# A change to a kernel

A Trainium2 kernel in raw Bass. Each change is traced through the code before it is run; then its result is given, and at the end why.

## The inputs

From the reference program:

~~~python
D_MODEL = 1024
BATCH = 1
SEQ = 512
DEPTH = 2
DEC_BATCH = 8
DEC_SEQ = 1
PAST_LEN = 1024
PAGE_SIZE = 128
HEAD_DIM = 64
D_MIX = D_MODEL
SB_HEADS = D_MIX // (4 * HEAD_DIM)
RET_HEADS = D_MIX // (4 * HEAD_DIM)
NSA_HEADS = D_MIX // (2 * HEAD_DIM)
NSA_KV = NSA_HEADS // 4
NSA_REP = NSA_HEADS // NSA_KV
D_SB = SB_HEADS * HEAD_DIM
D_RET = RET_HEADS * HEAD_DIM
D_NSA = NSA_HEADS * HEAD_DIM
D_NSA_KV = NSA_KV * HEAD_DIM
D_FF = 4 * D_MODEL
ROPE_THETA = 500000.0
ROT_DIM = HEAD_DIM // 4
RET_THETA = 10000.0
RET_CHUNK = 128
Q_BLOCK = 128
BLK_CMP = 32
BLK_SEL = 64
TOP_N = 16
WINDOW = 512
FORCE_SCORE = 1.0e4
NEG = -1.0e30
EPS = 1e-6
kernel_name = 'hymba_style_sb_retention_nsa_decoder_step'
~~~

The reference program's inputs, by name, type and shape:

~~~text
x_prompt: float32 [1, 512, 1024]
x_sample: float32 [8, 1, 1024]
cache_sb_k: float32 [2, 80, 128, 4, 64]
cache_sb_v: float32 [2, 80, 128, 4, 64]
cache_cmp_k: float32 [2, 80, 128, 2, 64]
cache_cmp_v: float32 [2, 80, 128, 2, 64]
cache_slc_k: float32 [2, 80, 128, 2, 64]
cache_slc_v: float32 [2, 80, 128, 2, 64]
state_win_k: float32 [2, 8, 512, 2, 64]
state_win_v: float32 [2, 8, 512, 2, 64]
state_ret: float32 [2, 8, 4, 64, 64]
page_table: int32 [8, 8]
norm1_g: float32 [2, 1024]
w_in: float32 [2, 1024, 3096]
nsa_q_norm: float32 [2, 64]
nsa_k_norm: float32 [2, 3, 64]
cmp_pos_k: float32 [2, 32, 64]
cmp_pos_v: float32 [2, 32, 64]
cmp_w_k: float32 [2, 64, 64]
cmp_w_v: float32 [2, 64, 64]
w_out: float32 [2, 1024, 1024]
norm2_g: float32 [2, 1024]
w_up: float32 [2, 1024, 4096]
w_down: float32 [2, 4096, 1024]
~~~

## The kernel

This version passes the check below. Parts that the changes do not touch are left out, as marked.

~~~python
import math
from contextlib import ExitStack
import numpy as np
import concourse.bass as bass
from concourse import mybir
F32 = mybir.dt.float32
BF16 = mybir.dt.bfloat16
I32 = mybir.dt.int32
ALU = mybir.AluOpType
ACT = mybir.ActivationFunctionType
AXX = mybir.AxisListType.X
P = 128
D = 1024
KD = D // P
SEQ, NB, DEPTH = 512, 8, 2
PAST, PAGE, NPAGE = 1024, 128, 8
HD = 64
TILES = SEQ // P + 1
# ... lines 19 to 23 left out
N_IN = 3096
SB_Q, SB_K, SB_V = 0, 256, 512
R_Q, R_K, R_V, R_G = 768, 1024, 1280, 1536
N_Q, C_K, C_V, S_K, S_V, W_K, W_V, N_G = 1792, 2304, 2432, 2560, 2688, 2816, 2944, 3072
# ... lines 28 to 31 left out
IT_WIN, IT_KW, IT_K, IT_VW, IT_V, IT_MIX, N_ITEMS = 0, 6, 7, 15, 16, 24, 42
# ... lines 33 to 37 left out
CONST_COLS = [("ident", 128), ("neg_ones", 128), ("neg_suffix", 128), ("neg_later", 128), ("ret_mask", 128),
              ("cos_r", TILES * 32), ("sin_r", TILES * 32), ("cos_n", TILES * 8), ("sin_n", TILES * 8),
              ("decay", TILES * 8), ("gam_last", 4), ("gam_one", 2), ("blk_ind", 4), ("blk_ind32", 32), ("sub_row", 1), ("grp", 64),
# ... lines 41 to 47 left out
N_CONST = _at
N_KEEP = CONST_AT["sb_neg"][0]
# ... lines 50 to 56 stand in the diff
        s, w = CONST_AT[name]
        c[:, s:s + w] = np.asarray(a, np.float32).reshape(P, w)
# ... lines 59 to 85 left out
    put("sub_row", (i % 16)[:, None])
# ... lines 87 to 101 left out
def rows(t):
    return P if t < 4 else NB
def cols(t):
    return slice(t * P, t * P + rows(t))
class Decoder:
# ... lines 107 to 114 left out
        self.ring = sb("ring", [P, SLOTS, SLOT])
# ... lines 116 to 129 left out
        self.gates = sb("gates", [P, TILES, 24])
        self.pos8_k = sb("pos8_k", [P, 8, HD])
        self.pos8_v = sb("pos8_v", [P, 8, HD])
        self.mapped = self.pos8_k[:].rearrange("p i d -> p (i d)")
# ... lines 134 to 141 left out
        self.pages = sb("pages", [P, NB], I32)
        self.row_f = sb("row_f", [P, NB])
        self.row_0 = sb("row_0", [P, 1])
        self.row_i = sb("row_i", [P, NB], mybir.dt.uint32)
        self.ps = ctx.enter_context(nc.psum_tensor("ps", [P, 8, 512], F32))
        self.psf = self.ps[:].rearrange("p b n -> p (b n)")
        self.proj = self.big[:, 0:TILES * N_IN].rearrange("p (t n) -> p t n", n=N_IN)
# ... lines 149 to 151 left out
        self.ttf = self.tt[:].rearrange("p j t -> p (j t)")
# ... lines 153 to 159 left out
        self.small_ready = new("small_ready")
        self.gain_ready = new("norm1_gain_ready")
        self.tables_ready = new("tables_ready")
# ... lines 163 to 173 left out
    def sem(self, name):
        return self.free_sems.pop(0)
    def c(self, name):
        s, w = CONST_AT[name]
        return self.cst[:, s:s + w]
# ... lines 179 to 192 left out
    def slot(self, i):
        return self.ring[:, i % SLOTS, :]
    def issue_until(self, sp, l, last):
        while self.issued < min(last, N_ITEMS):
# ... lines 197 to 203 left out
            dst, a = self.slot(i), self.ins
# ... lines 205 to 226 left out
    def load_w_in(self, sp, i, lay, ready):
        c = CHUNKS[i]
        src = self.ins["w_in"][lay, :, c * 512:(c + 1) * 512].rearrange("o (k p) n -> p (o k) n", p=P)
        sp.dma_start(self.slot(i).rearrange("p (k n) -> p k n", k=KD), src).then_inc(ready, 16)
# ... lines 231 to 234 left out
    def gather(self, pool, i):
# ... lines 236 to 239 left out
        for kind, (cache, off, w) in enumerate((("sb", 0, 256), ("slc", 2048, 128))):
            src = self.ins[f"cache_{cache}_{kv}"].rearrange("l n (s i) h d -> (l n s) (i h d)", s=16)
            pool.indirect_dma_start(out=self.slot(i)[:, off:off + 8 * w], out_offset=None, in_=src,
# ... lines 243 to 250 stand in the diff
        pool.indirect_dma_start(out=self.cmp_buffer(i), out_offset=None, in_=src,
                                in_offset=bass.IndirectOffsetOnAxis(ap=self.row_i[:, b:b + 1], axis=0)
                                ).then_inc(self.cmp_gathered[i % CMP_BUFS], 16)
    def program(self):
        nc = self.nc
        self.n_pool = self.ins["cache_sb_k"].shape[1]
# ... lines 257 to 270 left out
    def setup(self):
        nc, a = self.nc, self.ins
        first, x_ready = self.sem("first_consts"), [self.sem(f"x{t}_ready") for t in range(TILES)]
# ... lines 274 to 276 left out
        turned_of = lambda t, j: self.ps[:, 2 * (t % 2) + j, :].rearrange("p (k n) -> p k n", k=4)[:, :, 0:rows(t)]
        with nc.Block(no_gpsimd_drain=True) as block:
            @block.sync
            def _(sp):
                sp.dma_start(self.cst[:, 0:N_FIRST], self.consts[:, 0:N_FIRST]).then_inc(first, 16)
# ... lines 282 to 285 left out
                sp.dma_start(self.cst[:, N_FIRST:N_KEEP], self.consts[:, N_FIRST:N_KEEP]).then_inc(self.tables_ready, 16)
# ... lines 287 to 289 left out
            def _(act):
                self.load_gain(act, bass.ds(0, 1))
                act.preload_act_table_set("natural_log_exp_and_others")
                for t in range(TILES):
                    act.wait_ge(x_turned, t + 1)
                    act.activation(self.x_fm[:, 0:4, cols(t)], turned_of(t, 0), ACT.Copy).then_inc(low, 1)
# ... lines 296 to 300 left out
            def _(dve):
# ... lines 302 to 315 left out
            def _(pe):
                pe.wait_ge(first, 16)
# ... lines 318 to 334 left out
    def finish(self):
# ... lines 336 to 338 left out
        with nc.Block(no_gpsimd_drain=True) as block:
            @block.tensor
            def _(pe):
                for t in range(TILES):
# ... lines 343 to 345 left out
                    for k in range(KD):
                        ins = pe.transpose(self.ps[0:rows(t), 2 * (t % 2) + k // 4, (k % 4) * P:(k % 4 + 1) * P],
# ... lines 348 to 350 left out
            def _(act):
                for t in range(TILES):
                    act.wait_ge(turned, t + 1)
                    act.activation(y[0:rows(t), t, 0:512], self.ps[0:rows(t), 2 * (t % 2), :], ACT.Copy
                                   ).then_inc(low, 1)
            @block.vector
            def _(dve):
                for t in range(TILES):
                    dve.wait_ge(turned, t + 1)
                    dve.tensor_copy(y[0:rows(t), t, 512:1024], self.ps[0:rows(t), 2 * (t % 2) + 1, :]
                                    ).then_inc(high, 1)
            @block.sync
            def _(sp):
                for t in range(TILES):
# ... lines 365 to 367 left out
                    sp.dma_start(dst, y[0:rows(t), t, :]).then_inc(stored, 16)
# ... lines 369 to 371 left out
        def link(instr):
            n[0] += 1
            instr.then_inc(chain, 1)
            eng.wait_ge(chain, n[0])
# ... lines 376 to 390 left out
    def project(self):
        nc, l, pj = self.nc, self.l, self.proj
        plain_mm, plain_copied = self.sem("proj_plain_mm"), self.sem("proj_plain_copied")
        m_a, m_b, m_c, m_e, m_f, m_g = (self.sem("pm_" + n) for n in ("p1", "p2", "p6", "p7", "p4", "p3"))
        n_1, n_2, n_3 = self.sem("pm_snap1"), self.sem("pm_snap2"), self.sem("pm_snap3")
        s_ready, t_ready = self.sem("pm_sums"), self.sem("pm_x_sums")
        e11, e21, e12, e22 = (self.sem("pm_" + n) for n in ("c11", "c21", "c12", "c22"))
        back_done, out_ready = self.sem("proj_turned_back"), self.sem("proj_out")
        tail_mm, tail_read = self.sem("proj_tail_mm"), self.sem("proj_tail_copied")
        turned, t_copied = self.sem("qk_turned"), self.sem("qk_copied")
# ... lines 401 to 414 stand in the diff
        n1_v, n1_rt, n1_tmp = (self.scr[:, i * TOK:(i + 1) * TOK] for i in range(3))
        stage = self.scr[:, 2880:3200]
        NP = 12
        halves = (slice(0, H), slice(H, TOK))
        h0, h1 = halves
        lo, hi, LO, HI = (lambda k: 2 * k), (lambda k: 2 * k + 1), slice(0, 8, 2), slice(1, 8, 2)
        four = lambda x: x.rearrange("p (k n) -> p k n", k=4)
        x_sum = [four(self.ttf[:, 2080:3120]), four(self.ttf[:, 3120:4160]),
# ... lines 423 to 430 left out
        for c in range(6):
            self.freed[c] = ((m_f, 2 * c + 1), (s_ready, 4 * (2 * c + 1))) if c + SLOTS <= IT_KW else ()
        def weights(p):
            return self.slot(p // 2).rearrange("p (k j h n) -> p k j h n", k=KD, j=2, h=2)[:, :, p % 2]
# ... lines 435 to 437 left out
        rsv = rs.rearrange("p (t h) -> p t h", t=TILES)
# ... lines 439 to 445 stand in the diff
        tk = [self.scr[:, 2464 + 48 * i:2512 + 48 * i] for i in range(4)]
        def kview(t, n):
            return pj[0:n, t, C_K:N_G].rearrange("p (c x) -> p c x", c=3)[:, :, 0:P].rearrange(
                "p c (g d) -> p c g d", g=2)
        with nc.Block(no_gpsimd_drain=True) as block:
            @block.sync
            def _(sp):
# ... lines 453 to 457 left out
                sp.wait_ge(self.small_ready, self.n_small)
            @block.tensor
            def _(pe):
                ident = self.c("ident")
                n_turns = 0
                def turn_qk():
                    nonlocal n_turns
                    t, second = divmod(n_turns, 2)
                    n = rows(t)
                    pe.wait_ge(c_map_copied, 2)
# ... lines 468 to 477 left out
                def turn_ret(t):
                    n = rows(t)
# ... lines 480 to 486 left out
                def turn_back(u):
# ... lines 488 to 500 left out
                    for t in range(4 if only_sample(u) else 0, TILES):
# ... lines 502 to 509 stand in the diff
                        if i == NB:
                            pe.wait_ge(c_pool_copied, 1)
                        at = P + 32 * (i % NB)
                        pe.matmul(self.ps[:, 7, at:at + 32], c_sum[i % 8], self.c("blk_ind32"), start=True, stop=True,
                                  skip_group_check=True).then_inc(c_pooled, 1)
# ... lines 515 to 526 left out
                def p4_p3(p):
# ... lines 528 to 532 left out
                    ins.then_inc(m_f, 1)
                    pe.wait_ge(e22, p)
                    pe.wait_ge(s_ready, 4 * p)
# ... lines 536 to 549 left out
                for p in range(1, NP):
# ... lines 551 to 558 left out
                    if p in QK_TURNS:
                        turn_qk()
                    p2(p)
                    if p in QK_TURNS:
                        turn_qk()
                    if p == TAIL_AT + 1:
                        pe.wait_ge(tail_read, 1)
                        pe.transpose(self.ps[:, 7, 384:512], tail_fm, ident).then_inc(tail_mm, 1)
                    if p == MAP_AT:
                        pe.wait_ge(c_pool_copied, 2)
                        pe.matmul(self.ps[:, 7, P:3 * P], self.phi_k[:], c_pl[:, 0:256], start=True, stop=True,
                                  skip_group_check=True).then_inc(c_mapped, 1)
                    if p >= 2:
# ... lines 572 to 579 stand in the diff
                        pe.wait_ge(t_ready, 4)
                    for k in range(4):
# ... lines 582 to 590 left out
                    if p in QK_TURNS:
# ... lines 592 to 595 left out
                                        skip_group_check=True)
                    ins.then_inc(m_e, 1)
# ... lines 598 to 605 stand in the diff
                            ins = pe.matmul(self.ps[:, 7, P + half * P:2 * P + half * P],
                                            c_pl[:, 256 + half * P:256 + (half + 1) * P], self.phi_v[:], start=True, stop=True,
                                            skip_group_check=True)
                        ins.then_inc(c_mapped, 1)
                    if p == TAIL_AT:
                        pe.wait_ge(self.small_ready, self.n_small)
# ... lines 612 to 629 left out
            def _(act):
                n_turns = 0
                def copy_qk():
                    nonlocal n_turns
                    t, second = divmod(n_turns, 2)
                    n = rows(t)
                    act.wait_ge(turned, n_turns + 1)
                    src = self.ps[:, 7, P:4 * P].rearrange("p (j n) -> p j n", j=3)[:, :, 0:n]
                    if second:
                        act.activation(self.tt[:, T_NQ + 3, cols(t)], src[:, 0, :], ACT.Copy, scale=HD ** -0.5)
                        act.activation(self.tt[:, T_SK:T_SK + 2, cols(t)], src[:, 1:3, :], ACT.Copy).then_inc(t_copied, 1)
                    else:
                        act.activation(self.tt[:, T_NQ:T_NQ + 3, cols(t)], src, ACT.Copy, scale=HD ** -0.5
                                       ).then_inc(t_copied, 1)
                    n_turns += 1
                def copy_ret(t):
                    n = rows(t)
                    act.wait_ge(turned, 2 * TILES + t + 1)
                    src = self.ps[:, 2 * (t % 2), :].rearrange("p (j n) -> p j n", j=4)[:, :, 0:n]
                    act.activation(self.tt[:, T_RQ:T_RQ + 4, cols(t)], src, ACT.Copy).then_inc(t_copied, 1)
# ... lines 650 to 655 stand in the diff
                        if (c == 3 and f >= 2) or (c == 4 and f < 2):
                            r0 = 2 * (f % 2)
                            dst = pj[0:n, tiles, N_Q + r0 * P:N_Q + (r0 + 2) * P].rearrange(
                                "p t (r g d) -> p t r g d", r=2, g=2)[:, :, :, g, :]
                            src = src.rearrange("p t (r d) -> p t r d", r=2)
                        else:
                            c0 = {3: R_G, 4: C_K - 2 * P}.get(c, c * 512) + f * P
                            dst = pj[0:n, tiles, c0:c0 + P]
                        ins = act.activation(dst, src, ACT.Copy)
                    ins.then_inc(out_ready, 1)
                def snap(p, summed, u, h, done):
                    act.wait_ge(summed, p)
                    act.activation(fm(u)[:, h], bank(p, 0), ACT.Copy, scale=q_scale(p)).then_inc(done, 1)
                def head_squares(t):
                    n = rows(t)
                    if t >= 2:
                        act.wait_ge(sq_summed, t - 1)
# ... lines 673 to 685 stand in the diff
                    act.activation(n1_rt[:, hx], n1_v[:, hx], ACT.Ln).then_inc(n1_root, 1)
                    act.wait_ge(n1_root, 2 * x + 1)
                    act.activation(n1_rt[:, hx], n1_rt[:, hx], ACT.Exp, scale=-0.5).then_inc(n1_root, 1)
                for x in range(2):
                    act.wait_ge(plain_mm, x + 1)
                    act.activation(fm(x).rearrange("p (x n) -> p x n", x=2), self.ps[:, 2 * x:2 * x + 2, 0:H], ACT.Copy
                                   ).then_inc(plain_copied, 1)
                for p in range(1, NP + 1):
# ... lines 694 to 697 left out
                    if p == NORM_AT:
                        act.wait_ge(var_ready, 1)
                        act.activation(rs, ms, ACT.Ln).then_inc(root, 1)
                        act.wait_ge(root, 1)
                        act.activation(rs, rs, ACT.Exp, scale=-0.5).then_inc(root, 1)
                    if p in QK_TURNS:
                        copy_qk()
                        copy_qk()
                    if p == MAP_AT:
                        act.wait_ge(c_mapped, 1)
                        act.activation(self.mapped[:, 0:256], self.ps[:, 7, P:3 * P], ACT.Copy).then_inc(c_map_copied, 1)
                    if p >= 2:
                        act.wait_ge(m_f, p - 1)
                        act.activation(fm(2 * p - 1)[:, h0], bank(p - 1, 0), ACT.Copy, scale=q_scale(p - 1)).then_inc(e21, 1)
                    if p in QK_TURNS:
                        copy_qk()
                    if p == TAIL_AT + 1:
                        act.wait_ge(tail_mm, 2)
                        act.activation(pj[:, 0:4, N_G:N_IN],
                                       self.ps[:, 7, 384:512].rearrange("p (t n) -> p t n", t=4)[:, :, 0:24], ACT.Copy
                                       ).then_inc(tail_read, 1)
                        act.wait_ge(tail_read, 2)
                    if p == SQUARES_AT:
# ... lines 721 to 729 stand in the diff
                        copy_ret(0)
                        copy_ret(1)
                    take_back(2 * p - 2)
                    if p in QK_TURNS:
                        copy_qk()
                    if p == SQUARES_AT:
                        head_squares(2)
                    if p < NP:
# ... lines 738 to 746 stand in the diff
                    if p == TAIL_AT:
                        act.wait_ge(tail_mm, 1)
# ... lines 749 to 764 stand in the diff
            def _(dve):
                link = self.linker(dve, "proj_dve_chain")
# ... lines 767 to 776 left out
                for x in range(2):
# ... lines 778 to 783 left out
                    dve.wait_ge(n1_r, x + 1)
                    for k in range(KD):
# ... lines 786 to 798 stand in the diff
                        self.wait_item(dve, p // 2)
                    if p >= 2:
                        dve.wait_ge(m_e, p - 1)
                    dve.tensor_tensor(w_sum[0], w[:, LO, 1, :], w[:, HI, 1, :], ALU.add).then_inc(s_ready, 1)
                    dve.tensor_tensor(w_sum[2], w[:, LO, 0, :], w[:, LO, 1, :], ALU.subtract).then_inc(s_ready, 1)
                    dve.wait_ge(s_ready, 4 * p - 3)
                    dve.tensor_tensor(w_sum[1], w_sum[0], w[:, LO, 0, :], ALU.subtract).then_inc(s_ready, 1)
                def sum_4(p):
                    if p >= 2:
                        dve.wait_ge(m_g, p - 1)
                    dve.wait_ge(s_ready, 4 * p - 1)
                    dve.tensor_tensor(w_sum[3], weights(p)[:, HI, 0, :], w_sum[1], ALU.subtract).then_inc(s_ready, 1)
                def combine(p, u, h, x, done):
                    out, scale = fm(u)[:, h], q_scale(p)
                    if scale == 1.0:
                        dve.tensor_tensor(out, out, bank(p, x), ALU.add).then_inc(done, 1)
# ... lines 815 to 822 stand in the diff
                        dve.tensor_reduce(c_sum[i % 8], self.cmp_buffer(i).rearrange("p (i n) -> p n i", i=8), AXX, ALU.add
                                          ).then_inc(c_summed, 1)
                def head_sums():
                    for t in range(TILES):
                        n = rows(t)
                        dve.wait_ge(sq_made, t + 1)
                        dve.tensor_reduce(msv[0:n, t, 0:8], sq_q[t % 2][0:n], AXX, ALU.add)
                        dve.tensor_reduce(msv[0:n, t, 8:14], sq_k[t % 2][0:n], AXX, ALU.add).then_inc(sq_summed, 1)
                    dve.wait_ge(sq_summed, TILES)
# ... lines 832 to 837 left out
                def queries(t):
                    n = rows(t)
                    q = pj[0:n, t, N_Q:N_Q + 512].rearrange("p (h d) -> p h d", d=HD)
                    link(dve.tensor_tensor(q, q, rsv[0:n, t, 0:8].unsqueeze(2).broadcast_to([n, 8, HD]), ALU.mult))
                    link(dve.tensor_tensor(q, q, self.gq[0:n].unsqueeze(1).broadcast_to([n, 8, HD]), ALU.mult))
                    self.rope(dve, link, q, 8, cosn[0:n, t, :].unsqueeze(1).broadcast_to([n, 8, 8]),
# ... lines 844 to 856 stand in the diff
                    x = pj[0:n, t, R_Q:R_V].rearrange("p (h d) -> p h d", d=HD)
                    self.rope(dve, link, x, 32, cosr[0:n, t, :].unsqueeze(1).broadcast_to([n, 8, 32]),
                              sinr[0:n, t, :].unsqueeze(1).broadcast_to([n, 8, 32]),
                              [q[0:n].rearrange("p (h d) -> p h d", h=8) for q in t_ret], [n, 8])
                    dve.tensor_copy(self.spare[0:n, 1152 + t:1153 + t], self.c("sub_row")[0:n]).then_inc(roped, 1)
# ... lines 862 to 865 left out
                dve.tensor_tensor(x_sum[1], x[:, HI, h1], x_sum[0], ALU.subtract).then_inc(t_ready, 1)
                sums_123(1)
# ... lines 868 to 873 stand in the diff
                        dve.wait_ge(n_1, p)
                        combine(p, 2 * p, h0, 1, e11)
# ... lines 876 to 880 left out
                    if p == 1:
                        dve.tensor_copy(self.ident_b[:], self.c("ident"))
# ... lines 883 to 915 stand in the diff
                dec = self.c("decay").rearrange("p (t x) -> p t x", t=TILES)
                cosn = self.c("cos_n").rearrange("p (t x) -> p t x", t=TILES)
                sinn = self.c("sin_n").rearrange("p (t x) -> p t x", t=TILES)
                pool.wait_ge(rows_ready, 1)
                for i in range(CMP_BUFS):
                    self.gather_cmp(pool, i)
                pool.wait_ge(self.small_ready, self.n_small)
                for i in range(C_ITEMS):
                    pool.wait_ge(self.cmp_gathered[i % CMP_BUFS], 16 * (i // CMP_BUFS + 1))
# ... lines 925 to 928 left out
                    if i >= 1 and i - 1 + CMP_BUFS < C_ITEMS:
                        pool.wait_ge(c_summed, i)
                        self.gather_cmp(pool, i - 1 + CMP_BUFS)
                pool.wait_ge(rs_ready, 1)
                pool.wait_ge(self.tables_ready, 16)
                for t in range(TILES):
                    n = rows(t)
# ... lines 936 to 945 left out
                for t in range(TILES):
                    n = rows(t)
                    pool.wait_ge(roped, t + 1)
# ... lines 949 to 959 stand in the diff
                 (stage, self.consts[:, N_KEEP:N_CONST]),
# ... lines 961 to 963 left out
        loads += [(self.pages[16 * j:16 * (j + 1), :],
# ... lines 965 to 975 left out
        with self.nc.allow_non_contiguous_dma("small gains"):
            for dst, src in loads:
                sp.dma_start(dst, src).then_inc(self.small_ready, 16)
        self.n_small = 16 * len(loads)
# ... lines 980 to 983 left out
    def store_heads(self, sp):
        o, l, pj = self.outs, self.l, self.proj
# ... lines 986 to 995 left out
    def stick_breaking_and_retention(self):
        nc, pj, o, a = self.nc, self.proj, self.outs, self.ins
        lay = bass.ds(self.l, 1)
        kv_mm, kv_read, st_ready = (self.sem(s) for s in ("ret_kv_mm", "ret_kv_summed", "ret_state"))
        s_ready, masked, pv_done, o_taken = (self.sem(s) for s in ("ret_inner", "ret_masked", "ret_pv", "ret_out_read"))
# ... lines 1001 to 1007 left out
        weighted, pooled, p_copied, mapped = (self.sem(s) for s in ("cp_weighted", "cp_pooled", "cp_copied",
# ... lines 1009 to 1011 left out
        slot = self.slot(IT_K + 1)
# ... lines 1013 to 1037 left out
        with nc.Block(no_gpsimd_drain=True) as block:
            @block.tensor
            def _(pe):
# ... lines 1041 to 1059 left out
                def ret_scores(h):
# ... lines 1061 to 1066 left out
                    ins.then_inc(s_ready, 1)
# ... lines 1068 to 1121 left out
                pe.matmul(self.ps[0:16, 6, P:2 * P], pl[:, 16:32], self.phi_v[:], start=True, stop=True,
                          skip_group_check=True).then_inc(mapped, 1)
# ... lines 1124 to 1157 left out
            def _(act):
                def softplus(h):
# ... lines 1160 to 1163 left out
                    act.activation(e, e, ACT.Exp, scale=-1.0).then_inc(e_ready, 1)
                    act.wait_ge(e_ready, h + 1)
                    act.activation(e, e, ACT.Ln, bias=1.0).then_inc(ln_ready, 1)
                def weights(h):
                    l = lbuf[h % 2]
                    act.wait_ge(log_ready, h + 1)
                    act.activation(l, l, ACT.Exp).then_inc(w_ready, 1)
                def copy_turned(h):
                    act.wait_ge(w_turned, h + 1)
                    act.activation(ebuf[h % 2], sb_z[h % 2], ACT.Copy).then_inc(wt_copied, 1)
                def take_sb_output(x):
                    act.wait_ge(sb_done, 2 * x + 2)
                    act.activation(pj[:, 2 * x:2 * x + 2, SB_Q:SB_Q + 256],
                                   self.ps[:, 6, :].rearrange("p (a n) -> p a n", a=2), ACT.Copy).then_inc(sb_o_read, 1)
# ... lines 1178 to 1191 left out
                act.activation(r, var, ACT.Ln).then_inc(root, 1)
                act.wait_ge(root, 1)
                act.activation(r, r, ACT.Exp, scale=-0.5).then_inc(root, 1)
                act.wait_ge(s_var_ready, 1)
                act.activation(s_r, s_var, ACT.Ln).then_inc(s_root, 1)
                act.wait_ge(s_root, 1)
                act.activation(s_r, s_r, ACT.Exp, scale=-0.5).then_inc(s_root, 1)
                take_sb_output(1)
            @block.vector
            def _(dve):
# ... lines 1202 to 1217 left out
                def mask_inner(h):
                    dve.wait_ge(s_ready, h + 1)
# ... lines 1220 to 1251 left out
                dve.wait_ge(mapped, 1)
# ... lines 1253 to 1313 left out
            def _(sp):
# ... lines 1315 to 1317 left out
                sp.dma_start(s_g, self.gates[0:NB, 4, :]).then_inc(v_stored, 16)
# ... lines 1319 to 1350 left out
            def _(pool):
# ... lines 1352 to 1369 left out
    def sparse_attention(self):
        nc, l = self.nc, self.l
        prompt, sample = self.prompt_sparse(), self.sample_cached()
        def in_turn(eng, name):
            a, b = prompt[name](eng), sample[name](eng)
            step, live = 0, [a, b]
# ... lines 1376 to 1381 left out
        with nc.Block(no_gpsimd_drain=True) as block:
            @block.sync
            def _(sp):
# ... lines 1385 to 1390 left out
            def _(pe):
                in_turn(pe, "pe")
            @block.scalar
            def _(act):
                in_turn(act, "act")
            @block.vector
            def _(dve):
                in_turn(dve, "dve")
            @block.gpsimd
            def _(pool):
                for _ in sample["pool"](pool):
                    pass
    def prompt_sparse(self):
        pj = self.proj
# ... lines 1405 to 1426 left out
        slot = lambda u, g: (2 * u + g) % 4
# ... lines 1428 to 1451 left out
        def turn(pe, w, g):
            qt, br, _ = pairs[w]
# ... lines 1454 to 1498 left out
        def act_steps(act):
            def exp(u, g):
# ... lines 1501 to 1509 left out
                if br == 0:
                    act.activation(pr[:, 0:P], pr[:, 0:P], ACT.Exp).then_inc(exp_done, 2)
                else:
                    act.activation(pr[:, 0:nk], bank(u, g)[:, 0:nk], ACT.Exp, bias=nmax[slot(u, g)],
                                   accum_out=rsum[:, slot(u, g):slot(u, g) + 1]).then_inc(exp_done, 1)
            def scale(w, g):
# ... lines 1516 to 1521 left out
                act.activation(pr, pr, ACT.Copy, scale=rcp[:, k:k + 1]).then_inc(normed, 1)
            def copy(w, g):
# ... lines 1524 to 1530 left out
                if br == 0:
                    act.activation(ptc[n % 2], turn_bank(0)[:, 0:P], ACT.Copy).then_inc(copied, 2)
# ... lines 1533 to 1604 left out
    def sample_cached(self):
        pj, ident = self.proj, self.c("ident")
        sem = self.sem
# ... lines 1608 to 1674 left out
        def pe_steps(pe):
# ... lines 1676 to 1760 left out
            for step in range(2 * NB):
# ... lines 1762 to 1764 left out
                last = step == 2 * NB - 1
# ... lines 1766 to 1785 left out
        def copy_keys(eng, u):
# ... lines 1787 to 1791 left out
            else:
                eng.activation(kt[1], self.ps[:, 7, :], ACT.Copy).then_inc(copied[1], 1)
# ... lines 1794 to 1911 left out
        def act_steps(act):
# ... lines 1913 to 1921 left out
            act.activation(esb, esb, ACT.Exp, scale=-1.0).then_inc(e_r, 1)
            yield
            act.wait_ge(e_r, 1)
            act.activation(esb, esb, ACT.Ln, bias=1.0).then_inc(ln_r, 1)
            act.wait_ge(cmax, 1)
            act.activation(pcmp, pcmp, ACT.Exp, bias=sm(1), accum_out=sm(5)).then_inc(cexp, 1)
            yield
            act.wait_ge(w_max, 1)
            act.activation(pwin, pwin, ACT.Exp, bias=sm(3), accum_out=sm(11)).then_inc(w_exp, 1)
            yield
            act.wait_ge(s_max, 1)
            act.activation(pslc, pslc, ACT.Exp, bias=sm(9), accum_out=sm(14)).then_inc(s_exp, 1)
# ... lines 1934 to 1936 left out
            act.activation(sb_fill, z.rearrange("p (i b h) -> p b i h", i=8, b=NB), ACT.Exp).then_inc(w_r, 1)
# ... lines 1938 to 1974 left out
    def mix_and_mlp(self):
        nc, l, pj = self.nc, self.l, self.proj
        sem = self.sem
        turned, t_copied, s_placed = sem("op_turned"), sem("op_copied"), sem("op_sample_placed")
        m_a, m_b, m_c, m_e, m_f, m_g = (sem("mx_" + n) for n in ("p1", "p2", "p6", "p7", "p4", "p3"))
        n_1, n_2, n_3 = sem("mx_snap1"), sem("mx_snap2"), sem("mx_snap3")
        s_ready, e11, e21, e12, e22 = (sem("mx_" + n) for n in ("sums", "c11", "c21", "c12", "c22"))
# ... lines 1982 to 1992 left out
        for item in range(IT_MIX, N_ITEMS):
            last = 2 * (item - IT_MIX) + 2
# ... lines 1995 to 2015 left out
        def moving(u):
            kind, q, _ = units[u]
# ... lines 2018 to 2024 left out
        with nc.Block(no_gpsimd_drain=True) as block:
            @block.sync
            def _(sp):
# ... lines 2028 to 2043 left out
            def _(pe):
# ... lines 2045 to 2083 left out
                def p4_p3(u):
# ... lines 2085 to 2089 left out
                    ins.then_inc(m_f, 1)
                    pe.wait_ge(e22, u + 1)
                    pe.wait_ge(s_ready, 4 * u + 4)
# ... lines 2093 to 2096 left out
                for u in range(N + 1):
# ... lines 2098 to 2111 left out
                    if u < N:
# ... lines 2113 to 2118 left out
                        pe.wait_ge(s_ready, 4 * u + 3)
# ... lines 2120 to 2152 left out
            def _(pool):
# ... lines 2154 to 2200 left out
            def _(act):
                for x in range(2):
                    act.activation(self.xtv[:, x, 0:SEQ].rearrange("p (a n) -> p a n", a=2),
                                   pj[:, 2 * x:2 * x + 2, SB_Q:SB_Q + 256], ACT.Copy).then_inc(t_copied, 1)
                for t in range(4):
                    act.wait_ge(turned, t + 1)
                    act.activation(self.xtv[:, 2:4, cols(t)], self.ps[:, t, 0:256].rearrange("p (k n) -> p k n", k=2),
                                   ACT.Copy).then_inc(t_copied, 1)
# ... lines 2209 to 2212 left out
                def snap(u, j, summed, taken, done):
# ... lines 2214 to 2218 left out
                    act.activation(tmp(u, j), bank(u, 0), ACT.Copy).then_inc(done, 1)
                def square(u, j, f, h, made, n):
                    kind, q, i = units[u]
                    act.wait_ge(made, n)
                    act.activation(hid[q % 2][:, f, h], tmp(u, j), ACT.Square, scale=0.5).then_inc(hid_done, 1)
                for u in range(N + 1):
                    if u < N and u != 4:
                        snap(u, 0, m_a, p11, n_1)
                    if u == 5:
                        act.wait_ge(var_ready, 1)
                        act.activation(root_t, var, ACT.Ln).then_inc(root, 1)
                        act.wait_ge(root, 1)
                        act.activation(root_t, root_t, ACT.Exp, scale=-0.5).then_inc(root, 1)
                    if u < N and u != 4:
                        snap(u, 1, m_c, p12, n_2)
                    if u >= 1:
# ... lines 2235 to 2242 left out
                        if kind == "out":
# ... lines 2244 to 2249 left out
                            act.activation(xg[:, hi(i), :], self.x_fm[:, hi(i), :], ACT.Copy,
                                           scale=self.g2[:, hi(i):hi(i) + 1]).then_inc(gained, 1)
# ... lines 2252 to 2275 left out
            def _(dve):
                link = self.linker(dve, "mx_dve_chain")
                def weight_sums(u):
# ... lines 2279 to 2283 left out
                    dve.tensor_tensor(s[:, 0], w[:, LO, 1, :], w[:, HI, 1, :], ALU.add).then_inc(s_ready, 1)
                    dve.tensor_tensor(s[:, 2], w[:, LO, 0, :], w[:, LO, 1, :], ALU.subtract).then_inc(s_ready, 1)
                    dve.wait_ge(s_ready, 4 * u + 1)
                    dve.tensor_tensor(s[:, 1], s[:, 0], w[:, LO, 0, :], ALU.subtract).then_inc(s_ready, 1)
                    dve.wait_ge(s_ready, 4 * u + 3)
                    dve.tensor_tensor(s[:, 3], w[:, HI, 0, :], s[:, 1], ALU.subtract).then_inc(s_ready, 1)
# ... lines 2290 to 2306 left out
                for u in range(N + 1):
# ... lines 2308 to 2322 left out
                    if u >= 1:
                        w = u - 1
                        kind, q, i = units[w]
                        if kind == "up":
                            dve.wait_ge(e11, w + 1)
                            gated(w, 0, tmp(w, 0), r0)
                            dve.wait_ge(m_f, w + 1)
# ... lines 2330 to 2333 left out
                        else:
                            dve.wait_ge(m_f, w + 1)
# ... lines 2336 to 2396 left out
~~~

## The check

Each version is built for the chip and then run in the instruction-level simulator with its race detector on. The run must end, and the outputs must be finite and agree with the reference within bounds. A version can fail by a data race, a semaphore race, a deadlock, NaN or inf, wrong values, a read of memory that it has not written, or a refusal by the build. The simulator fills memory that was never written with NaN and refuses most reads of bytes that still belong to an earlier tile.

## Change 1, to the kernel above

~~~diff
--- before.py
+++ after.py
@@ -50,7 +50,7 @@
 N_FIRST = CONST_AT["neg_suffix"][0]
 SEMS_EVEN, SEMS_ODD = 80, 50
 VALUES_FROM = 34
-CMP_BUFS = 4
+CMP_BUFS = 3
 def shape_constants():
     c = np.zeros((P, N_CONST), np.float32)
     def put(name, a):
@@ -243,8 +243,8 @@
                                     in_offset=bass.IndirectOffsetOnAxis(ap=self.row_i[:, b:b + 1], axis=0)
                                     ).then_inc(self.gathered[i % SLOTS][kind], 16)
     def cmp_buffer(self, i):
-        x = i % CMP_BUFS
-        return self.proj[:, 4, 0:1024] if x == 3 else self.ttf[:, 4160 + 1024 * x:5184 + 1024 * x]
+        at = (4160, 5184, 6208)[i % CMP_BUFS]
+        return self.ttf[:, at:at + 1024]
     def gather_cmp(self, pool, i):
         kv, b = divmod(i, NB)
         src = self.ins[f"cache_cmp_{'kv'[kv]}"].rearrange("l n (s i) h d -> (l n s) (i h d)", s=16)
@@ -401,14 +401,16 @@
         ret_ready, q_ready, k_ready = self.sem("ret_roped"), self.sem("nsa_q_ready"), self.sem("nsa_k_ready")
         exps, var_ready, root, rs_ready = (self.sem(s) for s in ("gate_exp", "head_var", "head_root", "head_rstd"))
         sq_made, sq_summed = self.sem("head_squares"), self.sem("head_sums")
-        gate_made, roped = self.sem("ret_gate_made"), self.sem("ret_turned")
+        gate_log, gate_made, roped = self.sem("gate_log"), self.sem("gate_made"), self.sem("ret_turned")
         n1_var, n1_root, n1_r, xn_ready = self.sem("n1_var"), self.sem("n1_root"), self.sem("n1_r"), self.sem("n1_x")
         gain_halved = self.sem("n1_gain")
         rows_ready, c_weighted, c_summed, c_pooled, c_pool_copied, c_mapped, c_map_copied = (
             self.sem(s) for s in ("gather_rows", "cmp_weighted", "cmp_summed", "cmp_pooled", "cmp_pool_copied",
                                   "cmp_mapped", "cmp_map_copied"))
-        C_ITEMS, SUM_FROM, POOL_FROM, MAP_AT = 2 * NB, 3, 4, 8
-        TAIL_AT, SQUARES_AT, NORM_AT, GATES_AT, QK_TURNS = 2, 7, 8, 10, (10, 11)
+        C_ITEMS, MAP_AT = 2 * NB, 9
+        sums_at = {3: (0, 3), 4: (3, 6), 5: (6, 9), 6: (9, 12), 7: (12, 16)}
+        pool_at = {4: (0, 2, 3), 5: (3, 5, 6), 6: (6, 8, 9), 7: (9, 11, 12), 8: (12, 14, 16)}
+        TAIL_AT, SQUARES_AT, NORM_AT, GATES_AT, QK_TURNS = 2, 8, 9, 10, (10, 11)
         c_sum = [self.spare[:, P * x:P * (x + 1)] for x in range(8)]
         c_pl = pj[:, 4, 1024:1536]
         H = TOK // 2
@@ -439,7 +441,7 @@
         tmp70 = self.scr[:, 2656:2726]
         sq_q = [pj[:, 2 * x, 1024:1536].rearrange("p (h d) -> p h d", d=HD) for x in range(2)]
         sq_k = [pj[:, 2 * x + 1, 1024:1408].rearrange("p (h d) -> p h d", d=HD) for x in range(2)]
-        e_rg = [self.slot(4)[:, 256 * t:256 * (t + 1)] for t in range(TILES)]
+        e_rg = self.slot(4)[:, 0:256 * TILES].rearrange("p (t n) -> p t n", t=TILES)
         tq = [self.scr[:, 2080 + 64 * i:2144 + 64 * i] for i in range(4)]
         t_ret = [self.spare[:, 256 * i:256 * (i + 1)] for i in range(4)]
         tail_fm = self.scr[:, 2336:2336 + P]
@@ -502,8 +504,8 @@
                         dst = self.ps[:, 3, t * P:(t + 1) * P] if t < 4 else sample_bank(u)
                         ins = pe.transpose(dst, fm(u)[:, cols(t)], ident)
                     ins.then_inc(back_done, 1)
-                def pool_keys(n, step):
-                    for i in range(4 * n + 2 * step, 4 * n + 2 * step + 2):
+                def pool_keys(first, last):
+                    for i in range(first, last):
                         pe.wait_ge(c_summed, i + 1)
                         if i == 0:
                             pe.wait_ge(tail_read, 2)
@@ -572,8 +574,8 @@
                         p4_p3(p - 1)
                     if p in QK_TURNS:
                         turn_qk()
-                    if POOL_FROM <= p < POOL_FROM + 4:
-                        pool_keys(p - POOL_FROM, 0)
+                    if p in pool_at:
+                        pool_keys(*pool_at[p][0:2])
                     pe.wait_ge(n_1, p)
                     pe.wait_ge(s_ready, 4 * p - 1)
                     if p == 1:
@@ -598,8 +600,8 @@
                     turn_back(2 * p - 1)
                     if p in QK_TURNS:
                         turn_qk()
-                    if POOL_FROM <= p < POOL_FROM + 4:
-                        pool_keys(p - POOL_FROM, 1)
+                    if p in pool_at:
+                        pool_keys(*pool_at[p][1:3])
                     if p == MAP_AT:
                         pe.wait_ge(c_map_copied, 1)
                         for half in range(2):
@@ -650,6 +652,8 @@
                 def take_back(u):
                     c, f = place(u)
                     act.wait_ge(back_done, u + 1)
+                    if u == 16:
+                        act.wait_ge(sq_summed, TILES)
                     for n, tiles, src in ((P, slice(0, 4), self.ps[:, 3, :]), (NB, slice(4, 5), sample_bank(u)))[only_sample(u):]:
                         src = src.rearrange("p (t n) -> p t n", n=P)
                         g = {3: 0, 4: 1}.get(c)
@@ -673,13 +677,25 @@
                     act.activation(sq_q[t % 2][0:n], pj[0:n, t, N_Q:N_Q + 512].rearrange("p (h d) -> p h d", d=HD), ACT.Square)
                     act.activation(sq_k[t % 2][0:n].rearrange("p (c g) d -> p c g d", c=3), kview(t, n), ACT.Square
                                    ).then_inc(sq_made, 1)
-                def gate_exps(t):
-                    n = rows(t)
-                    if t == 0:
-                        act.wait_ge(m_f, 9)
-                        act.wait_ge(s_ready, 36)
-                    act.activation(self.gates[0:n, t, :], pj[0:n, t, N_G:N_IN], ACT.Exp, scale=-1.0)
-                    act.activation(e_rg[t][0:n], pj[0:n, t, R_G:R_G + 256], ACT.Exp, scale=-1.0).then_inc(exps, 1)
+                def take_pooled(n):
+                    act.wait_ge(c_pooled, NB * (n + 1))
+                    act.activation(c_pl[:, 256 * n:256 * (n + 1)], self.ps[:, 7, P:3 * P], ACT.Copy
+                                   ).then_inc(c_pool_copied, 1)
+                gate_parts = ((self.gates[:, 0:4, :], pj[:, 0:4, N_G:N_IN]), (self.gates[0:NB, 4, :], pj[0:NB, 4, N_G:N_IN]),
+                              (e_rg[:, 0:4, :], pj[:, 0:4, R_G:R_G + 256]), (e_rg[0:NB, 4, :], pj[0:NB, 4, R_G:R_G + 256]))
+                def gate_exps():
+                    act.wait_ge(m_f, 9)
+                    act.wait_ge(s_ready, 36)
+                    for e, x in gate_parts:
+                        act.activation(e, x, ACT.Exp, scale=-1.0).then_inc(exps, 1)
+                def gate_logs():
+                    act.wait_ge(exps, 4)
+                    for e, _ in gate_parts:
+                        act.activation(e, e, ACT.Ln, bias=1.0).then_inc(gate_log, 1)
+                def gate_values():
+                    act.wait_ge(gate_log, 4)
+                    for e, _ in gate_parts:
+                        act.activation(e, e, ACT.Exp, scale=-1.0).then_inc(gate_made, 1)
                 for x in range(2):
                     hx = slice(x * H, (x + 1) * H)
                     act.wait_ge(n1_var, x + 1)
@@ -721,9 +737,8 @@
                         act.wait_ge(out_ready, 12)
                         head_squares(0)
                         head_squares(1)
-                    if p == MAP_AT + 1:
-                        act.wait_ge(c_mapped, 2)
-                        act.activation(self.mapped[:, 256:512], self.ps[:, 7, P:3 * P], ACT.Copy).then_inc(c_map_copied, 1)
+                    if p == 6:
+                        take_pooled(0)
                     if p < NP:
                         snap(p, m_c, 2 * p, h1, n_2)
                     if p == NP:
@@ -738,9 +753,6 @@
                         snap(p, m_e, 2 * p + 1, h1, n_3)
                     if p == SQUARES_AT:
                         head_squares(3)
-                    if p == GATES_AT:
-                        gate_exps(0)
-                        gate_exps(1)
                     take_back(2 * p - 1)
                     if p in QK_TURNS:
                         copy_qk()
@@ -749,16 +761,18 @@
                         act.activation(tail_fm, self.ps[:, 7, P:2 * P], ACT.Copy)
                         act.activation(pj[0:NB, 4, N_G:N_IN], self.ps[0:NB, 7, 2 * P:2 * P + 24], ACT.Copy
                                        ).then_inc(tail_read, 1)
-                    if p in (POOL_FROM + 1, POOL_FROM + 3):
-                        n = (p - POOL_FROM) // 2
-                        act.wait_ge(c_pooled, NB * (n + 1))
-                        act.activation(c_pl[:, 256 * n:256 * (n + 1)], self.ps[:, 7, P:3 * P], ACT.Copy
-                                       ).then_inc(c_pool_copied, 1)
+                    if p == 8:
+                        take_pooled(1)
+                    if p == MAP_AT:
+                        act.wait_ge(c_mapped, 2)
+                        act.activation(self.mapped[:, 256:512], self.ps[:, 7, P:3 * P], ACT.Copy).then_inc(c_map_copied, 1)
                     if p == SQUARES_AT:
                         head_squares(4)
                     if p == GATES_AT:
-                        for t in range(2, TILES):
-                            gate_exps(t)
+                        gate_exps()
+                    if p == GATES_AT + 1:
+                        gate_logs()
+                        gate_values()
                 for t in range(2, TILES):
                     copy_ret(t)
             @block.vector
@@ -786,13 +800,6 @@
                         dve.scalar_tensor_tensor(out=self.xtv[:, k, hx], in0=self.x_fm[:, k, hx],
                                                  scalar=self.g1[:, k:k + 1], in1=n1_rt[:, hx], op0=ALU.mult, op1=ALU.mult
                                                  ).then_inc(xn_ready, 1)
-                dve.wait_ge(self.tables_ready, 16)
-                dve.wait_ge(self.small_ready, self.n_small)
-                link(dve.tensor_copy(self.row_f[:], self.pages[:]))
-                link(dve.tensor_scalar(self.row_f[:], self.row_f[:], 16.0, self.c("sub_row"), ALU.mult, ALU.add))
-                link(dve.tensor_scalar(self.row_f[:], self.row_f[:], self.row_0[:], None, ALU.add))
-                dve.tensor_copy(self.row_i[:], self.row_f[:]).then_inc(rows_ready, 1)
-                link(dve.tensor_scalar(self.row_0[:], self.row_0[:], float(16 * self.n_pool), None, ALU.add))
                 def sums_123(p):
                     w = weights(p)
                     if p % 2 == 0:
@@ -815,8 +822,8 @@
                     else:
                         dve.scalar_tensor_tensor(out=out, in0=bank(p, x), scalar=scale, in1=out, op0=ALU.mult, op1=ALU.add
                                                  ).then_inc(done, 1)
-                def sum_items(n):
-                    for i in range(4 * n, 4 * n + 4):
+                def sum_items(first, last):
+                    for i in range(first, last):
                         dve.wait_ge(c_weighted, i + 1)
                         if i >= 8:
                             dve.wait_ge(c_pooled, i - 7)
@@ -844,13 +851,6 @@
                               sinn[0:n, t, :].unsqueeze(1).broadcast_to([n, 8, 8]),
                               [z[0:n].rearrange("p (h d) -> p h d", h=8) for z in tq], [n, 8])
                     dve.tensor_copy(tq[0][0:n, 0:1], tq[1][0:n, 0:1]).then_inc(q_ready, 1)
-                def make_gates(t):
-                    n = rows(t)
-                    dve.wait_ge(exps, t + 1)
-                    dve.tensor_scalar(self.gates[0:n, t, :], self.gates[0:n, t, :], 1.0, None, ALU.add)
-                    link(dve.tensor_scalar(e_rg[t][0:n], e_rg[t][0:n], 1.0, None, ALU.add))
-                    dve.reciprocal(self.gates[0:n, t, :], self.gates[0:n, t, :])
-                    dve.reciprocal(e_rg[t][0:n], e_rg[t][0:n]).then_inc(gate_made, 1)
                 def ret_rope(t):
                     n = rows(t)
                     dve.wait_ge(out_ready, 18)
@@ -868,6 +868,13 @@
                 dve.tensor_tensor(x_sum[2], x[:, HI, h1], x[:, LO, h1], ALU.subtract).then_inc(t_ready, 1)
                 dve.wait_ge(t_ready, 2)
                 dve.tensor_tensor(x_sum[3], x[:, HI, h0], x_sum[1], ALU.subtract).then_inc(t_ready, 1)
+                dve.wait_ge(self.tables_ready, 16)
+                dve.wait_ge(self.small_ready, self.n_small)
+                link(dve.tensor_copy(self.row_f[:], self.pages[:]))
+                link(dve.tensor_scalar(self.row_f[:], self.row_f[:], 16.0, self.c("sub_row"), ALU.mult, ALU.add))
+                link(dve.tensor_scalar(self.row_f[:], self.row_f[:], self.row_0[:], None, ALU.add))
+                dve.tensor_copy(self.row_i[:], self.row_f[:]).then_inc(rows_ready, 1)
+                link(dve.tensor_scalar(self.row_0[:], self.row_0[:], float(16 * self.n_pool), None, ALU.add))
                 for p in range(1, NP + 1):
                     if p < NP:
                         dve.wait_ge(m_b, p)
@@ -883,33 +890,28 @@
                         dve.tensor_copy(self.sb_neg_b[:], stage[:, 0:128])
                         dve.tensor_copy(self.nsa_neg_b[:], stage[:, 128:256])
                         dve.tensor_copy(self.cmp_neg_b[:], stage[:, 256:320])
-                    if SUM_FROM <= p < SUM_FROM + 4:
-                        sum_items(p - SUM_FROM)
+                    if p in sums_at:
+                        sum_items(*sums_at[p])
                     if p == SQUARES_AT:
                         head_sums()
                     if p == NORM_AT:
                         head_roots()
-                        queries(0)
-                        queries(1)
-                    if p == 9:
-                        for t in range(2, TILES):
+                        for t in range(3):
                             queries(t)
                     if p == 10:
-                        for t in range(3):
+                        for t in range(3, TILES):
+                            queries(t)
+                        for t in range(2):
                             ret_rope(t)
                     if p == 11:
-                        for t in range(3, TILES):
+                        for t in range(2, TILES):
                             ret_rope(t)
-                        make_gates(0)
-                        make_gates(1)
                     if p < NP:
                         dve.wait_ge(m_e, p)
                         dve.wait_ge(n_3, p)
                         combine(p, 2 * p + 1, h1, 2, e22)
                     if p + 1 < NP:
                         sums_123(p + 1)
-                for t in range(2, TILES):
-                    make_gates(t)
             @block.gpsimd
             def _(pool):
                 link = self.linker(pool, "proj_pool_chain")
@@ -949,11 +951,10 @@
                     x = pj[0:n, t, R_Q:R_V].rearrange("p (h d) -> p h d", d=HD)
                     pool.tensor_tensor(x, x, dec[0:n, t, :].unsqueeze(2).broadcast_to([n, 8, HD]), ALU.mult
                                        ).then_inc(ret_ready, 1)
-                for t in range(TILES):
-                    n = rows(t)
-                    pool.wait_ge(gate_made, t + 1)
-                    x = pj[0:n, t, R_G:R_G + 256]
-                    pool.tensor_tensor(x, x, e_rg[t][0:n], ALU.mult)
+                for n, tiles, made in ((P, slice(0, 4), 3), (NB, slice(4, 5), 4)):
+                    pool.wait_ge(gate_made, made)
+                    x = pj[0:n, tiles, R_G:R_G + 256]
+                    pool.tensor_tensor(x, x, e_rg[0:n, tiles, :], ALU.mult)
     def small_loads(self, sp, stage):
         a, o, lay = self.ins, self.outs, bass.ds(self.l, 1)
         loads = [(self.w_tail[:, :, 0:24], a["w_in"][lay, :, N_G:N_IN].rearrange("o (k p) n -> p (o k) n", p=P)),
~~~

### Trace

1. Hunks in order.
- `CMP_BUFS` 4→3; `cmp_buffer` becomes three `ttf` ranges.
- `project` names: `gate_log` semaphore added, `MAP_AT` 8→9, `SQUARES_AT` 7→8, `NORM_AT` 8→9, tables `sums_at`/`pool_at`.
- `e_rg` becomes one 3-D view of slot 4.
- PE: `pool_keys(first, last)` at p=4..8, bank 7 columns 128:384.
- ACT: `take_back(16)` waits `sq_summed`; `gate_exps`/`gate_logs`/`gate_values` over four parts; `take_pooled` at p=6 and p=8; the second mapped copy moves to the end of p=9.
- DVE: page-row arithmetic moved below the x sums; `make_gates` removed; `queries` and `ret_rope` respread.
- Pool: gate product in two instructions, waiting on `gate_made` 3 and 4.

2. Gather buffers. Old x=0,1,2 gave 4160, 5184, 6208, so the three ranges are the old ones; only `self.proj[:, 4, 0:1024]` is dropped. Pool primes items 0..2. At i=1 it waits `c_summed` 1 and gathers item 3 into buffer 0, whose item 0 is summed. At i=13 it waits 13 and gathers 15 into buffer 0, last held by item 12. The count `16 * (i // CMP_BUFS + 1)` for i=15 is 96, and buffer 0 receives items 0,3,6,9,12,15: six gathers. Closed.

3. Can sums and pooling wait on each other? DVE sums 0..2 at p=3, 3..5 at p=4, 6..8 at p=5, 9..11 at p=6, 12..15 at p=7. PE pools 0,1 then 2 at p=4; 3,4 then 5 at p=5; 6,7 then 8 at p=6; 9,10 then 11 at p=7; 12,13 then 14,15 at p=8. Every item is summed one product earlier. Backwards, `dve.wait_ge(c_pooled, i - 7)`: item 8 at p=5 needs 1 (PE p=4); item 11 at p=6 needs 4 (PE p=5); item 15 at p=7 needs 8 (PE first half of p=6). No cycle in the printed waits.

4. Column reuse in bank 7. Item 8 rewrites columns 128:160 after `pe.wait_ge(c_pool_copied, 1)`. ACT's `take_pooled(0)` at p=6 waits `c_pooled` 8, met by PE's first half of p=6, before ACT's second snap. PE waits for the copy only at the end of p=6, so ACT is not held. `take_pooled(1)` at the end of p=8 needs 16, which PE gives after `turn_back(15)` from sums made at DVE p=7. Closed.

5. Could a sample transpose enter bank 7 while ACT reads the pooled columns at p=6? The Trainium skill says two engines in one bank and quadrant collide even on different columns. `sample_bank` is left out, as are the waits inside `turn_back`, so no finding can rest on it. The removed copy at `p == MAP_AT + 1` stood at this same place in the ACT loop and read the same columns, though for another unit. This remains residual uncertainty.

6. Maps at p=9. PE waits `c_pool_copied` 2, writes bank 7, increments `c_mapped`. ACT at p=9 waits 1, copies, increments `c_map_copied`; PE then makes the second map, and ACT waits `c_mapped` 2 after `take_back(17)`. `turn_qk` at p=10 waits `c_map_copied` 2 before rewriting the bank. The destination `mapped` is `pos8_k`; pooled item 16 follows all sums, hence all weightings. Closed.

7. Suspicion: `c_pl` is `pj[:, 4, 1024:1536]`, and units placed there overwrite it. `ret_rope` needs R_Q and R_K at `out_ready` 18, which fits units 16..19 being chunk 2, columns 1024:1536. `take_back(16)` and `(17)` at p=9 write the sample rows of 1024:1280, the half read by the first map; ACT has already waited `c_mapped` 1. The second map reads 1280:1536, rewritten by units 18 and 19 at p=10, after ACT waited `c_mapped` 2. Closed under this placement.

8. The same chunk overlays `sq_q`/`sq_k` in tiles 0..3. DVE `head_sums` is now at p=8. `if u == 16: act.wait_ge(sq_summed, TILES)` orders its reads before the overwrite. Can ACT and DVE lock at p=8? `head_squares(0)` and `(1)` need only ACT's own `out_ready` 12 and come before the second snap; `head_squares(2)` waits `sq_summed` 1 after that snap; the third snap precedes `head_squares(3)`. `head_squares(4)` comes after `take_pooled(1)`, supplied by step 4 without DVE's p=8 sums. No cycle.

9. Norms and queries. ACT at p=9 waits `var_ready` from DVE p=8 and gives `root`. DVE makes queries 0..2 at p=9 and 3,4 at p=10. Ten turns over p=10 and 11 means five each: turns 0..4 use t=0,0,1,1,2 and the rest t=2,3,3,4,4. Three ready queries suffice at p=10, five at p=11. `ret_rope` at p=10 waits 18 units, written by ACT p=9. Its `t_ret` overlays `c_sum` in `spare`, last read by PE at p=8; DVE has since waited `m_e` 9, and the Trainium skill states that matmuls complete in program order. Closed.

10. Gates. `e_rg` is 5*256=1280 columns of slot 4, holding weights for p=8 and 9; ACT waits `m_f` 9 and `s_ready` 36, so direct weight reads through p4 of product 9 and all four sums are over. Shapes: [128,4,24], [8,24], [128,4,256], [8,256] on both sides. R_G was covered by `out_ready` 12, N_G by `tail_read` 2, both waited on ACT.

11. Each stage waits for all four results of the previous one: `exps` 4, then `gate_log` 4. The Trainium skill says same-engine read-after-write needs a semaphore on the Vector engine and records a stale ScalarE accumulator read; these waits supply it here. Arithmetic: exp(-ln(1+exp(-x))) equals 1/(1+exp(-x)), and all functions fit the preloaded exp-and-log set. Only rows 0:8 of tile 4 are read, and those are written.

12. Pool waits 3 for the first RG part and 4 for the sample part, matching the order of `gate_parts`; ScalarE is strict FIFO and is the only incrementer. Operands are SBUF with equal 3-D shapes. With `make_gates` gone, its waits on `exps` go too; no printed DVE line needs the gates afterwards.

13. Moved row block. Pool still waits `rows_ready`; `row_0` is advanced after the linked row result. `stage` is read at p=1, still after the `small_ready` wait. The x sums need neither table nor small loads on the printed lines; lines 862 to 865 are left out. One added semaphore brings the printed names, with both linkers, to 49, within either of 50 and 80 if nothing hidden adds more than one.

14. Weighing. No certain fault was found. The riskiest new access is the later map beside `take_back(16)`, closed by ACT's `c_mapped` 1 and 2 waits. Residual risk is a bank 7 overlap in step 5. The forecast is a pass.

Verdict before the run: it passes the check (chance of passing: 80 in 100).

### Result

The version failed with a data race.

~~~text
RaceCondition: Single-core race (core 0)
READ(ring) without proper synchronization with prior op WRITE(ring) that updates slot0_first_ready to 16, but this READ only waited on slot0_first_ready >= 0. The prior op is SDMA packets on HWDGE queue of SP (qSPDynamicHW) engines 0,1,2,3,4,5,6,7,8,9,10,11,12,13,14,15 (#6 on engine 0).
Prior Instruction I-58 :  SP DMACopy out=[dt.float32@ring_set:[[12288, 128], [512, 8], [1, 512]]] in=[dt.float32@in_w_in_set+1536:[[3096, 128], [396288, 8], [1, 512]]] queue=qSPDynamicHW mode=Copy oob_is_err=True cce_op=AluOpType.bypass single_packet=False ant_dge_precooked=True  update:S[slot0_first_ready]+=16
Current Instruction I-1524 : DVE TensorTensor out=[dt.float32@big_set:[[16640, 128], [1, 512]]] in=[dt.float32@ring_set+384:[[12288, 128], [1024, 4], [1, 128]], dt.float32@ring_set+896:[[12288, 128], [1024, 4], [1, 128]]] op=AluOpType.add  update:S[even11]++1
~~~

## Trying a fix

Step 13 moved the row block and asked only what the x sums need; `sums_123(1)` stands among them. The message's read takes columns 384 and 896 of `ring`: in `weights(1)` these are `w[:, LO, 1, :]` and `w[:, HI, 1, :]` of slot 0. I-58 is SP's load of that slot, counted by `slot0_first_ready`, on which DVE had waited for 0 only. `sums_123` calls `wait_item` for even p alone, so product 1 has no wait of its own. Before the change, `tables_ready` and `small_ready` were waited on ahead of it, and the version passed; moving both waits below `x_sum[3]` took that cover away. The small loads follow I-58 on SP's queue. The repair has to put these waits ahead of the weight read again. Moving `sums_123(1)` below the row block does so and leaves the x sums early. Later even products call `wait_item`, and odd ones share their slot, so no other printed sum has this slip.

~~~diff
--- before.py
+++ after.py
@@ -865,5 +865,4 @@
                 dve.wait_ge(t_ready, 1)
                 dve.tensor_tensor(x_sum[1], x[:, HI, h1], x_sum[0], ALU.subtract).then_inc(t_ready, 1)
-                sums_123(1)
                 dve.tensor_tensor(x_sum[2], x[:, HI, h1], x[:, LO, h1], ALU.subtract).then_inc(t_ready, 1)
                 dve.wait_ge(t_ready, 2)
@@ -876,4 +875,5 @@
                 dve.tensor_copy(self.row_i[:], self.row_f[:]).then_inc(rows_ready, 1)
                 link(dve.tensor_scalar(self.row_0[:], self.row_0[:], float(16 * self.n_pool), None, ALU.add))
+                sums_123(1)
                 for p in range(1, NP + 1):
                     if p < NP:
~~~

DVE again passes `tables_ready` and `small_ready` before it reads slot 0, as in the passing version. `s_ready` and `t_ready` keep their totals, and the x sums never read the weight sums. The two waits are met by loads that the passing version already awaited at an earlier place, so no cycle appears. The main risk is a second fault that this early stop hid, such as the bank 7 overlap left open in step 5. Chance of passing: 84 in 100.

The patched version passed the check.

The run confirms that the two waits ahead of `sums_123(1)` order the read, in the simulator only, not on a chip. It orders more than needed: the sums also wait for the table loads, the small loads and the row arithmetic, none of which they use. Moving only the waits above them would leave out the row arithmetic, and a wait for 16 on the load's own `slot0_first_ready` would order this read without them. So "has to put these waits ahead" is too strict. "asked only what the x sums need" is false: step 13 also checked `rows_ready` and `stage`. "The small loads follow I-58" guesses at left-out lines, so the printed lines do not show how these waits, which do not name slot 0, come to cover it.

## Why change 1 failed

The Trainium skill's page "DMA: Bandwidth & Descriptors" gives the rule: only the full 16 means that all data landed, and an increment lands only after every earlier write from its SDMA engine. So waits on other, likely later, SP loads could protect the slot before the change; which of the two did is not pinned. On a chip the sums could read bytes that the load has not yet written; whether the load loses that race was not run.

The trace in hindsight. Step 13 went wrong. It said "The x sums need neither table nor small loads on the printed lines", then turned to counting semaphores. It asked what the moved block itself, the `stage` reads at p=1 and the x sums need. It did not ask what else the two waits ordered for DVE instructions they used to precede. Step 14 therefore placed the residual risk in step 5 and missed this read.

The neighbour was printed: `sums_123(1)` stands just after the `x_sum[1]` line, above the block's new position. Searching for a DVE wait on slot 0 would have found none on the printed lines before that read: the printed `n1_r` wait concerns the norm, and the printed `dve.wait_ge(t_ready, 2)` comes after the read and concerns the x sums. Some DVE lines before it are left out, so the printed lines were enough for a suspicion, which the message then settled.

The trace's count of 49 semaphores is right, and step 5's open question about bank 7 is not what this message reports; the patched version passed without touching it.

To carry over. When a wait is moved later on an engine's stream, list every read and write that it used to precede, and check that some remaining wait still orders each one after the work it depends on; a DMA wait may have been ordering an earlier load that it does not name.
